# A change to a kernel

A Trainium2 kernel in raw Bass. Each change is traced through the code before it is run; then its result is given, and at the end why.

## The inputs

From the reference program:

~~~python
D_MODEL = 1024
BATCH = 1
SEQ = 1024
DEPTH = 1
N_META = 16
MIX_WIDTH = D_MODEL
ATTN_WIDTH = MIX_WIDTH // 2
POOL_WIDTH = MIX_WIDTH - ATTN_WIDTH
ATTN_HEAD_DIM = 64
ATTN_HEADS = ATTN_WIDTH // (2 * ATTN_HEAD_DIM)
ATTN_VALUE_DIM = 2 * ATTN_HEAD_DIM
POOL_WINDOWS = (2, 4, 8, 16)
POOL_GROUPS = len(POOL_WINDOWS)
POOL_GROUP_DIM = POOL_WIDTH // POOL_GROUPS
IN_WIDTH = 3 * ATTN_WIDTH + POOL_WIDTH
N_EXPERTS = 16
EXPERT_CAPACITY_FACTOR = 2
D_FF = 2048
ROPE_THETA = 10000.0
Q_BLOCK = 128
EPS = 1e-6
kernel_name = "hymba_diffattn_pool_ecmoe_block"
_drawn_inputs = setup_inputs
def setup_inputs(seed: int = 0) -> dict:
    key = jax.random.key(seed)
    ks = jax.random.split(key, 20)
    f32 = jnp.float32
    nrm = lambda k, shape, s: jax.random.normal(k, shape, f32) * s
    gain = lambda k, shape: 1.0 + 0.01 * jax.random.normal(k, shape, f32)
    return {
        "x": nrm(ks[0], (BATCH, SEQ, D_MODEL), 1.0),
        "meta_tokens": nrm(ks[1], (N_META, D_MODEL), 1.0),
        "ln1_g": gain(ks[2], (DEPTH, D_MODEL)),
        "w_in": nrm(ks[3], (DEPTH, D_MODEL, IN_WIDTH), D_MODEL ** -0.5),
        "q_norm_g": gain(ks[4], (DEPTH, ATTN_HEAD_DIM)),
        "k_norm_g": gain(ks[5], (DEPTH, ATTN_HEAD_DIM)),
        "lambda_q1": nrm(ks[6], (DEPTH, ATTN_HEAD_DIM), 0.1),
        "lambda_k1": nrm(ks[7], (DEPTH, ATTN_HEAD_DIM), 0.1),
        "lambda_q2": nrm(ks[8], (DEPTH, ATTN_HEAD_DIM), 0.1),
        "lambda_k2": nrm(ks[9], (DEPTH, ATTN_HEAD_DIM), 0.1),
        "subln_g": gain(ks[10], (DEPTH, ATTN_VALUE_DIM)),
        "pool_w": nrm(ks[11], (DEPTH, POOL_GROUPS, POOL_GROUP_DIM, POOL_GROUP_DIM), POOL_GROUP_DIM ** -0.5),
        "pool_scale": gain(ks[12], (DEPTH, POOL_WIDTH)),
        "w_out": nrm(ks[13], (DEPTH, MIX_WIDTH, D_MODEL), MIX_WIDTH ** -0.5),
        "ln2_g": gain(ks[14], (DEPTH, D_MODEL)),
        "w_router": nrm(ks[15], (DEPTH, D_MODEL, N_EXPERTS), D_MODEL ** -0.5),
        "w_gate": nrm(ks[16], (DEPTH, N_EXPERTS, D_MODEL, D_FF), D_MODEL ** -0.5),
        "w_up": nrm(ks[17], (DEPTH, N_EXPERTS, D_MODEL, D_FF), D_MODEL ** -0.5),
        "w_down": nrm(ks[18], (DEPTH, N_EXPERTS, D_FF, D_MODEL), D_FF ** -0.5),
    }
def setup_inputs(seed=0):
    import zlib
    import numpy as np
    out = dict(_drawn_inputs(seed))
    spreads = {}
    factors = {'ln1_g': 4.781,
     'q_norm_g': 8.0,
     'k_norm_g': 7.616,
     'lambda_q1': 11.607,
     'lambda_k2': 22.328,
     'subln_g': 64.0,
     'pool_scale': 21.987,
     'ln2_g': 18.195}
    for name, (base, spread) in spreads.items():
        noise = np.random.default_rng([zlib.crc32(name.encode()), seed]).standard_normal(out[name].shape)
        drawn = base * np.exp(spread * noise) if base else spread * noise
        out[name] = __import__('jax').numpy.asarray(drawn.astype(out[name].dtype))
    for name, factor in factors.items():
        out[name] = (out[name] * factor).astype(out[name].dtype)
    return out
~~~

## The kernel

This version passes the check below. Parts that the changes do not touch are left out, as marked.

~~~python
from contextlib import ExitStack
import numpy as np
import concourse.bass as bass
from concourse import mybir
F32 = mybir.dt.float32
F32R = mybir.dt.float32r
BF16 = mybir.dt.bfloat16
U32 = mybir.dt.uint32
I32 = mybir.dt.int32
ACT = mybir.ActivationFunctionType
ALU = mybir.AluOpType
AX = mybir.AxisListType
P = 128
# ... lines 14 to 16 left out
L = SEQ + META
KD = D // P
NT = -(-L // P)
HEADS = 4
DH = 64
DV = 2 * DH
GROUPS = 4
# ... lines 24 to 30 left out
SCALE = DH ** -0.5
ROWS = [min(P, L - P * t) for t in range(NT)]
CHUNK3 = [(3 * P * c, sum(ROWS[3 * c:3 * c + 3])) for c in range(NT // 3)]
OFF = (0, 348, 694)
WID = (348, 346, 346)
CHS, CHW = 346, 348
LS = 3 * CHW
KEY0 = [OFF[c] + P * j for c in range(3) for j in range(3)]
KEYS = [(P, P, WID[c] - 2 * P)[j] for c in range(3) for j in range(3)]
KPOS = [CHW * c + OFF[c] - CHS * c + P * j for c in range(3) for j in range(3)]
PADW = 8
LP = L + 2 * PADW
ROUNDS = -(-CAP // 8)
SLOT = 8 * 512
FT = FF // P
RAW, CUT = 4, 3
CG, CD = FF // 256, D // 256
CH = CG + CD
TILES = 2 * CH
SMALL = 204160
# ... lines 51 to 58 stand in the diff
def constants():
    c = np.zeros((P, C_END), np.float32)
# ... lines 61 to 67 stand in the diff
        count = np.minimum(t + w // 2, L) - np.maximum(t - w // 2, 0)
        edge = (w / count).astype(np.float32)
        c[:, C_EDGE + 16 * g:C_EDGE + 16 * g + 8] = edge[:8]
        c[:, C_EDGE + 16 * g + 8:C_EDGE + 16 * g + 16] = edge[-8:]
    half = DH // 2
    freq = np.float32(10000.0) ** (-np.arange(half, dtype=np.float32) / np.float32(half))
    ang = t.astype(np.float32)[None, :] * freq[p % half][:, None]
    c[:, C_COS:C_COS + L] = np.cos(ang)
    c[:, C_SIN:C_SIN + L] = np.sin(ang) * np.where(p % DH < half, -1.0, 1.0)[:, None]
    return c
def block_kernel(nc, x, meta_tokens, ln1_g, w_in, q_norm_g, k_norm_g, lambda_q1, lambda_k1,
# ... lines 79 to 82 left out
    parts = nc.dram_tensor("parts", [2 * HEADS, 2, P, L], F32, kind="Internal").ap()
    ctx = ExitStack()
    with ctx:
        def sem(name):
            return ctx.enter_context(nc.semaphore(name))
        base = -(-nc.sbuf_base // 64) * 64
        def at(name, offset, shape, dt=F32):
            return nc.alloc_sbuf_tensor_at(name, [P] + shape, dt, offset=base + offset)
# ... lines 91 to 93 left out
        v_hi = at("v_hi", 133248, [NT, HEADS * DV], F32R)
        v_lo = at("v_lo", 151680, [NT, HEADS * DV], F32R)
        trig_r = at("trig_r", 170112, [2 * L])
        tmp_r = at("tmp_r", 178432, [9 * CHW])
        stage = [at(f"stage{i}", 190976 + i * 2784, [2, CHW], F32R) for i in (0, 1)]
# ... lines 99 to 112 left out
        def cut(region, at, n, **how):
            part = region[:, at:at + n]
            return part.rearrange("p (a b) -> p a b", **how) if how else part
        def xt(t):
            return px_r[:, t * D:(t + 1) * D] if t < NT - 1 else x_last[:, :]
        hT = mix_r[:, :].rearrange("p (k t) -> p k t", k=KD)
        w_in_sb = [slot(s).rearrange("p (k n) -> p k n", k=KD) for s in range(4)]
        cosT, sinT = trig_r[:, 0:L], trig_r[:, L:2 * L]
# ... lines 121 to 127 stand in the diff
        mixT = hT
        w_out_sb = [w[:, :].rearrange("p (k n) -> p k n", k=KD) for w in w_out_r]
        hx = [cut(out_r, i * D, D) for i in (0, 1)]
        h2 = [cut(out_r, (2 + i) * D, D) for i in (0, 1)]
        hn = [cut(out_r, (4 + i) * D, D) for i in (0, 1)]
        hnT = [cut(out_r, (6 + i) * D, D, a=KD) for i in (0, 1)]
        g2 = out_r[:, 8 * D:9 * D]
        affT = trig_r[0:E, D:D + L]
        lgT = tmp_r[0:E, 0:NT * P]
        lg = cut(tmp_r, NT * P, NT * E, a=NT)
        mv, mif, mi = (tmp_r[0:E, at:at + 8 * ROUNDS] for at in (1500, 1700, 1900))
# ... lines 139 to 157 left out
        xg_r, xgx_r, y_r, yx_r = (next_at(n, [D]) for n in ("xg", "xgx", "y", "yx"))
        xg, xgx, y_sb, yx_sb = xg_r[:, :], xgx_r[0:CAPX, :], y_r[:, :], yx_r[0:CAPX, :]
        assert place[0] <= SMALL
        nc_rest = [SMALL]
        def sb(name, shape, dt=F32):
            here = nc_rest[0]
            nc_rest[0] += -(-int(np.prod(shape[1:])) * 4 // 32) * 32
            return nc.alloc_sbuf_tensor_at(name, shape, dt, offset=base + here)
# ... lines 166 to 172 stand in the diff
        wr = sb("wr", [P, KD, E])
        g1 = sb("g1", [P, KD])
        gq = sb("gq", [P, 2])
        sg = sb("sg", [P, 2])
        psc = sb("psc", [P, GROUPS])
        lamv = sb("lamv", [P, 4, DH])
        lamj = sb("lamj", [P, DH])
        lam = sb("lam", [P, 5])
# ... lines 181 to 196 left out
        s_cst, s_trig, s_par, s_lam, s_g2 = (sem(n) for n in ("s_cst", "s_trig", "s_par", "s_lam", "s_g2"))
        s_x = [sem(f"s_x{t}") for t in range(NT)]
        s_win = [sem(f"s_win{j}") for j in range(4)]
        s_small = sem("s_small")
        s_wout = [sem("s_wout0"), sem("s_wout1")]
        s_stage = [sem("s_stage0"), sem("s_stage1")]
        s_stk = [sem("s_stk0"), sem("s_stk1")]
        v_lo_ready = sem("v_lo_ready")
        eps_set, pad_set = sem("eps_set"), sem("pad_set")
        ssq, var_ready, std_ready, xs_ready, xtr, hT_ready = (
            sem(n) for n in ("ssq", "var_ready", "std_ready", "xs_ready", "xtr", "hT_ready"))
        proj_done, proj_taken, ms_done, sw_done, rt_ready, qk_ready, sq_ready = (
            sem(n) for n in ("proj_done", "proj_taken", "ms_done", "sw_done", "rt_ready", "qk_ready",
                             "sq_ready"))
        dve_chain, pool_chain, pads_set, win_ready, pool_d = (
            sem(n) for n in ("dve_chain", "pool_chain", "pads_set", "win_ready", "pool_d"))
# ... lines 213 to 218 stand in the diff
        osq, oms, ort, o_ready = sem("osq"), sem("oms"), sem("ort"), sem("o_ready")
        s_half, h_ready = sem("s_half"), sem("h_ready")
        s_hx, s_hp = [sem("s_hx0"), sem("s_hx1")], [sem("s_hp0"), sem("s_hp1")]
        wo_done, h2_ready, ssq2, var2, std2, hn_ready, hn_tr, hnT_ready, rout_done, lgT_ready = (
            sem(n) for n in ("wo_done", "h2_ready", "ssq2", "var2", "std2", "hn_ready", "hn_tr",
                             "hnT_ready", "rout_done", "lgT_ready"))
        s_sums, s_table = [sem("s_sums0"), sem("s_sums1")], [sem("s_table0"), sem("s_table1")]
        lg_tr, lg_sub, lg_exp, aff_ready, aff_tr, ids_ready, ids_tr, route_ready = (
            sem(n) for n in ("lg_tr", "lg_sub", "lg_exp", "aff_ready", "aff_tr", "ids_ready",
                             "ids_tr", "route_ready"))
        s_w = [[sem(f"s_w{i}{h}") for h in (0, 1)] for i in range(RAW)]
        gidx_set, s_gath, s_gathx, xg_tr, xh_ready, xl_ready = (
            sem(n) for n in ("gidx_set", "s_gath", "s_gathx", "xg_tr", "xh_ready", "xl_ready"))
        hi_ready, lo_ready, tile_done, part_ready, gu_ready, silu_ready, ahi_ready = (
            sem(n) for n in ("hi_ready", "lo_ready", "tile_done", "part_ready", "gu_ready", "silu_ready",
                             "ahi_ready"))
        a_pool, a_mul, a_dve, ypart_ready, y_ready, y_tr, y_taken, gcur_set = (
            sem(n) for n in ("a_pool", "a_mul", "a_dve", "ypart_ready", "y_ready", "y_tr", "y_taken", "gcur_set"))
        sidx_set, s_scat, s_scatx, s_out = (sem(n) for n in ("sidx_set", "s_scat", "s_scatx", "s_out"))
        STEPS = HEADS * NT
        TURNS = STEPS + 3
        TRIOS = STEPS // 3
        half_turns = {s: n for n, s in enumerate([s for s in range(3, TURNS) if s % 3 < 2][:2 * NT])}
        b7_use = {}
        for s in range(TURNS):
            if s in half_turns:
                b7_use["half", half_turns[s]] = len(b7_use)
# ... lines 246 to 256 stand in the diff
            sp.dma_start(cst[:], consts[:, 0:C_COS]).then_inc(s_cst, 16)
            for t in range(NT):
                if t == 0:
                    sp.dma_start(xt(0)[0:META, :], meta_tokens).then_inc(s_x[0], 16)
                    sp.dma_start(xt(0)[META:P, :], x[0, 0:P - META, :]).then_inc(s_x[0], 16)
                else:
                    a = P * t - META
                    sp.dma_start(xt(t)[0:ROWS[t], :], x[0, a:a + ROWS[t], :]).then_inc(s_x[t], 16)
            with nc.allow_non_contiguous_dma(reason="small parameters"):
                sp.dma_start(g1[:], ln1_g.rearrange("o (k p) -> p (o k)", p=P)).then_inc(s_par, 16)
                for m in range(2):
                    at = slice(DH * m, DH * m + DH)
# ... lines 269 to 272 left out
            for j in (2, 3, 0, 1):
                sp.dma_start(w_in_sb[j], w_in[0].rearrange("(k p) n -> p k n", p=P)[:, :, 512 * j:512 * j + 512]
                             ).then_inc(s_win[j], 16)
                if j == 2:
                    sp.dma_start(trig_r[:], consts[:, C_COS:C_END]).then_inc(s_trig, 16)
# ... lines 278 to 286 left out
            for i in range(6 * HEADS):
                n, c = i // 3, i % 3
                sp.wait_ge(qk_ready, i + 1)
                sp.dma_start(parts[n, :, :, OFF[c]:OFF[c] + WID[c]].rearrange("a p t -> p a t"),
                             stage[i % 2][:, :, 0:WID[c]].bitcast(F32)).then_inc(s_stage[i % 2], 16)
            sp.wait_ge(proj_done, ITEMS)
            load_w_out(0)
            sp.wait_ge(pool_done, 3 * GROUPS)
# ... lines 295 to 359 left out
        def _(pool):
            steps = [0]
            def link(ins):
                steps[0] += 1
                ins.then_inc(pool_chain, 1)
                pool.wait_ge(pool_chain, steps[0])
            pool.memset(eps[:], EPS).then_inc(eps_set, 1)
            pool.wait_ge(xtr, NT)
            for g in range(GROUPS):
                pool.memset(pbuf[:, g, 0:PADW], 0.0).then_inc(pads_set, 1)
                pool.memset(pbuf[:, g, PADW + L:LP], 0.0).then_inc(pads_set, 1)
            pool.wait_ge(pads_set, 2 * GROUPS)
            n = 0
            for g in range(GROUPS):
                pool.wait_ge(proj_taken, G0 + 3 * (g + 1))
                src = pbuf[:, g, :]
                for lv in range(g + 1):
                    reach = 2 ** g - 2 ** lv if lv else 2 ** g - 1
                    lo, hi = PADW - reach, PADW + L + reach
                    a, b = (1, 0) if lv == 0 else (2 ** (lv - 1), 2 ** (lv - 1))
                    if lv == 0 and g:
                        pool.wait_ge(pool_d, g)
                    dst = lev[n % 2]
                    ins = pool.tensor_tensor(dst[:, lo:hi], src[:, lo - a:hi - a], src[:, lo + b:hi + b], ALU.add)
                    if lv < g:
                        link(ins)
                    src = dst
                    n += 1
                ins.then_inc(win_ready, 1)
            def load_heads(h):
                for i in (0, 1):
                    pool.wait_ge(s_stage[i], 16 * 3 * (h + 1))
                for half in range(2):
                    at = slice(DH * half, DH * half + DH)
                    for m in range(2):
                        pool.dma_start(stk[h % 2][at, m, 0:2, :],
# ... lines 396 to 402 stand in the diff
            load_heads(2)
            pool.wait_ge(scores, 4 * NT)
            load_heads(3)
            def gather(e):
                pool.tensor_copy(gidx[:, 0:1], idx[:, 0, bass.ds(e, 1)]).then_inc(gidx_set, 1)
                pool.tensor_copy(gidx[0:CAPX, 1:2], idx[0:CAPX, 1, bass.ds(e, 1)]).then_inc(gidx_set, 1)
                pool.wait_ge(gidx_set, 2)
                pool.indirect_dma_start(xg, None, table, bass.IndirectOffsetOnAxis(ap=gidx[:, 0:1], axis=0)
# ... lines 411 to 414 left out
            def scatter(e, first):
# ... lines 416 to 422 left out
                pool.indirect_dma_start(sums, bass.IndirectOffsetOnAxis(ap=sidx[:, 0:1], axis=0), y_sb, None,
                                        compute_op=ALU.add).then_inc(s_scat, 16)
                pool.indirect_dma_start(sums, bass.IndirectOffsetOnAxis(ap=sidx[0:CAPX, 1:2], axis=0), yx_sb, None,
                                        compute_op=ALU.add).then_inc(s_scatx, 16)
                pool.sem_clear(sidx_set)
            for t in range(NT):
# ... lines 429 to 431 left out
                pool.tensor_tensor(hx[b][0:R, :], hx[b][0:R, :], hp_r[b][0:R, :], ALU.add).then_inc(h_ready, 1)
# ... lines 433 to 435 left out
            def hidden(e, c, first=False):
# ... lines 437 to 440 left out
                pool.tensor_tensor(act_f[c % 2][:], silu[c % 2][:], up, ALU.mult).then_inc(a_pool, 1)
                pool.tensor_tensor(a_bf[:, 2 * c:2 * c + 2, :], silu[c % 2][:], up, ALU.mult).then_inc(a_pool, 1)
                pool.wait_ge(ahi_ready, CG * e + c + 1)
                pool.tensor_tensor(a_hl[:, 2 * c:2 * c + 2, CAP:2 * CAP], act_f[c % 2][:],
                                   a_hl[:, 2 * c:2 * c + 2, 0:CAP].bitcast(F32), ALU.subtract).then_inc(a_pool, 1)
# ... lines 446 to 467 left out
        def _(act):
# ... lines 469 to 481 left out
            def rope_root(i):
                act.wait_ge(ms_done, i + 1)
                if i >= 2:
                    act.wait_ge(qk_ready, i - 1)
                W = WID[i % 3]
                act.activation(rt[i % 2][:, 0:W], PS[:, 4 + i % 2, 0:W], ACT.Sqrt, bias=eps[:, 0:1]).then_inc(rt_ready, 1)
            act.wait_ge(s_par, 16 * 7)
            for t in range(NT):
                act.wait_ge(proj_done, t + 1)
                act.activation(v_hi[0:KEYS[t], t, :], PS[0:KEYS[t], t % 4, :], ACT.Copy).then_inc(proj_taken, 1)
            for n in range(3 * GROUPS):
                i, g, c = G0 + n, n // 3, n % 3
                act.wait_ge(proj_done, i + 1)
                act.activation(pbuf[:, g, PADW + OFF[c]:PADW + OFF[c] + WID[c]], PS[:, i % 4, 0:WID[c]], ACT.Copy
                               ).then_inc(proj_taken, 1)
            for i in range(6 * HEADS):
                n, W, bank = i // 3, WID[i % 3], (Q0 + i) % 4
                act.wait_ge(proj_done, Q0 + i + 1)
                if i >= 2:
                    act.wait_ge(ms_done, i - 1)
                act.activation(sq[i % 2][:, 0:W], PS[:, bank, 0:W], ACT.Square).then_inc(sq_ready, 1)
                if i >= 3:
                    act.wait_ge(qk_ready, i - 2)
                    act.wait_ge(sw_done, 4 * (i - 2))
                act.activation(qg[i % 3][:, 0:W], PS[:, bank, 0:W], ACT.Identity, scale=gq[:, n % 2:n % 2 + 1]
                               ).then_inc(proj_taken, 1)
                if i:
                    rope_root(i - 1)
                if i >= 2:
                    act.wait_ge(qk_ready, i - 1)
                act.wait_ge(proj_taken, Q0 + i + 1)
                half = DH // 2
                for b in range(P // half):
                    src, dst = slice(half * b, half * b + half), slice(half * (b ^ 1), half * (b ^ 1) + half)
                    act.activation(qs_r[i % 2][dst, 0:W], qg[i % 3][src, 0:W], ACT.Copy).then_inc(sw_done, 1)
# ... lines 517 to 519 left out
            def exps(s, m):
# ... lines 521 to 527 left out
                act.activation(p[0:R, :].rearrange("p (c t) -> p c t", c=3), PS[0:R, 3 * m:3 * m + 3, 0:CHW], ACT.Exp,
# ... lines 529 to 535 left out
            def take_hi(s, b):
                R, col = ROWS[s % NT], (s % 3) * P
                act.wait_ge(tr_done, 3 * s + b + 1)
                if s % 3 == 0 and s:
                    act.wait_ge(pv_third, s - 3 + b + 1)
                act.activation(aT_hi[:, 3 * b:3 * b + 3, col:col + R],
                               PS[:, 6, 0:3 * P].rearrange("p (n r) -> p n r", n=3)[:, :, 0:R], ACT.Copy).then_inc(tr_hi, 1)
            def take_pv(j):
                h, at = j // 3, 3 * P * (j % 3)
                N = sum(ROWS[3 * (j % 3):3 * (j % 3) + 3])
                act.wait_ge(pv_third, 3 * j + 3)
                act.activation(mixT[:, h, at:at + N], PS[:, 7, 0:N], ACT.Copy).then_inc(b7_taken, 1)
            def take_pool(n):
                g, c = n // 3, n % 3
                act.wait_ge(pool_done, n + 1)
                act.activation(mixT[:, HEADS + g, OFF[c]:OFF[c] + WID[c]], PS[:, n % 4, 0:WID[c]], ACT.Identity,
# ... lines 552 to 558 left out
            for n in range(3 * GROUPS):
                take_pool(n)
            def square_o(j):
                at, W = CHUNK3[j // HEADS]
                if j >= 2:
                    act.wait_ge(oms, j - 1)
                act.activation(o_sq[j % 2][:, 0:W], mixT[:, j % HEADS, at:at + W], ACT.Square).then_inc(osq, 1)
            def root_o(j):
                W = CHUNK3[j // HEADS][1]
                act.wait_ge(oms, j + 1)
                if j >= 2:
                    act.wait_ge(o_ready, j - 1)
                act.activation(o_rt[j % 2][:, 0:W], PS[:, o_bank(j), 0:W], ACT.Sqrt, bias=eps[:, 0:1]).then_inc(ort, 1)
            for i in (0, 1):
                act.wait_ge(s_stage[i], 16 * 3 * HEADS)
            for s in range(TURNS):
                turn = 0 <= s - 2 < STEPS
                if turn:
                    take_hi(s - 2, 0)
                if s < STEPS:
                    exps(s, 0)
                if turn:
                    take_hi(s - 2, 1)
                if 0 <= s - 1 < STEPS:
                    scale_map1(s - 1)
                if s < STEPS:
# ... lines 585 to 599 stand in the diff
                act.wait_ge(hn_tr, t + 1)
                if t >= 2:
                    act.wait_ge(rout_done, t - 1)
                act.activation(hnT[t % 2][:, :, 0:R], two_banks(4).rearrange("p (k r) -> p k r", k=KD)[:, :, 0:R],
                               ACT.Copy).then_inc(hnT_ready, 1)
            def take_logits(t):
                R = ROWS[t]
                act.wait_ge(rout_done, t + 1)
# ... lines 608 to 616 stand in the diff
                if t >= 2:
                    act.wait_ge(s_table[b], 16 * (t // 2))
                    act.wait_ge(hn_tr, t - 1)
                act.activation(hn[b][0:R, :], h2[b][0:R, :], ACT.Square, accum_out=st2[0:R, 0, t:t + 1]).then_inc(ssq2, 1)
                act.wait_ge(var2, t + 1)
                act.activation(st2[0:R, 2, t:t + 1], st2[0:R, 1, t:t + 1], ACT.Sqrt).then_inc(std2, 1)
                if t:
                    take_logits(t - 1)
# ... lines 625 to 710 left out
        def _(dve):
            steps = [0]
            def count(ins):
                steps[0] += 1
                ins.then_inc(dve_chain, 1)
                return steps[0]
            def link(ins):
                dve.wait_ge(dve_chain, count(ins))
            def scale_rows(t):
                R = ROWS[t]
                dve.wait_ge(std_ready, t + 1)
                link(dve.reciprocal(st[0:R, 3, t:t + 1], st[0:R, 2, t:t + 1]))
                dve.tensor_scalar(xt(t)[0:R, :], xt(t)[0:R, :], st[0:R, 3, t:t + 1], None, ALU.mult).then_inc(xs_ready, 1)
            def take_xt(t):
                R = ROWS[t]
                dve.wait_ge(xtr, t + 1)
                for b in range(2):
                    gain = g1[:, 4 * b:4 * b + 4].unsqueeze(2).broadcast_to([P, 4, R])
                    dve.tensor_tensor(hT[:, 4 * b:4 * b + 4, P * t:P * t + R],
                                      PS[:, 2 * (t % 2) + b, :].rearrange("p (k r) -> p k r", k=4)[:, :, 0:R],
                                      gain, ALU.mult).then_inc(hT_ready, 1)
            for t in range(NT + 2):
                if t < NT:
                    R = ROWS[t]
                    dve.wait_ge(ssq, t + 1)
                    dve.tensor_scalar(st[0:R, 1, t:t + 1], st[0:R, 0, t:t + 1], 1.0 / D, EPS, ALU.mult, ALU.add
# ... lines 737 to 743 left out
            for t in range(NT):
                R = KEYS[t]
                dve.wait_ge(proj_taken, t + 1)
                dve.tensor_tensor(v_lo[0:R, t, :], PS[0:R, t % 4, :], v_hi[0:R, t, :].bitcast(F32), ALU.subtract
                                  ).then_inc(v_lo_ready, 1)
            dve.wait_ge(s_lam, 64)
            for m in range(2):
                ins = dve.tensor_tensor_reduce(lamj[:], lamv[:, 2 * m, :], lamv[:, 2 * m + 1, :], 1.0, 0.0,
                                               ALU.mult, ALU.add, lam[:, m:m + 1])
                ins.then_inc(lam_dot, 1)
                dve.wait_ge(lam_dot, m + 1)
            dve.tensor_scalar(sg[:, 1:2], sg[:, 0:1], 1.0 - LAM_INIT, None, ALU.mult)
            def pool_diff(g):
                w = WINDOWS[g]
                s = lev[(sum(range(g + 2)) - 1) % 2]
                dve.wait_ge(win_ready, g + 1)
                for a, b in ((PADW, 0), (PADW + L - 8, 8)):
                    link(dve.tensor_tensor(s[:, a:a + 8], s[:, a:a + 8], edge[:, g, b:b + 8], ALU.mult))
                dve.scalar_tensor_tensor(out=pbuf[:, g, PADW:PADW + L], in0=s[:, PADW:PADW + L], scalar=1.0 / w,
                                         in1=pbuf[:, g, PADW:PADW + L], op0=ALU.mult, op1=ALU.subtract
                                         ).then_inc(pool_d, 1)
            dve.wait_ge(s_trig, 16)
# ... lines 766 to 783 stand in the diff
            link(dve.tensor_tensor(lam[:, 4:5], lam[:, 2:3], lam[:, 3:4], ALU.subtract))
            link(dve.tensor_scalar(lam[:, 4:5], lam[:, 4:5], LAM_INIT, None, ALU.add))
            def row_max(s, m):
                R = ROWS[s % NT]
                dve.wait_ge(scores, 2 * s + m + 1)
                return count(dve.tensor_reduce(mx[0:R, s % 2, m:m + 1], PS[0:R, 3 * m:3 * m + 3, 0:CHW], AX.XY, ALU.max))
            def exp_bias(s, m, max_done):
                R, b = ROWS[s % NT], s % 2
                dve.wait_ge(dve_chain, max_done)
                dve.tensor_scalar(nb[0:R, b, m:m + 1], mx[0:R, b, m:m + 1], -SCALE, None, ALU.mult).then_inc(nb_ready, 1)
            def twice_counted(s):
                R, b = ROWS[s % NT], s % 2
                dve.wait_ge(exp_done, 2 * s + 2)
                for m, p in enumerate((probs_a[s % 3], probs_b[b])):
                    twice = p[0:R, :].rearrange("p (c t) -> p c t", c=3)[:, 1:3, 0:2]
                    done = count(dve.tensor_reduce(zs[0:R, b, 1, m:m + 1], twice, AX.XY, ALU.add))
                return done
            def row_sums(s, twice_done):
                R, b = ROWS[s % NT], s % 2
                dve.wait_ge(dve_chain, twice_done)
                link(dve.tensor_tensor(zs[0:R, b, 2, :], zs[0:R, b, 0, :], zs[0:R, b, 1, :], ALU.subtract))
                return count(dve.reciprocal(zs[0:R, b, 3, :], zs[0:R, b, 2, :]))
            def map1_factor(s, recip_done):
                R, b = ROWS[s % NT], s % 2
                dve.wait_ge(dve_chain, recip_done)
                dve.tensor_tensor(rl[0:R, b:b + 1], zs[0:R, b, 3, 1:2], lam[0:R, 4:5], ALU.mult).then_inc(rl_ready, 1)
            def difference(s):
                R, b = ROWS[s % NT], s % 2
                dve.wait_ge(map1_ready, s + 1)
                dve.scalar_tensor_tensor(out=probs_a[s % 3][0:R, :], in0=probs_a[s % 3][0:R, :],
                                         scalar=zs[0:R, b, 3, 0:1], in1=probs_b[b][0:R, :],
                                         op0=ALU.mult, op1=ALU.subtract).then_inc(diff_ready, 1)
            def take_lo(s, b):
                R, col = ROWS[s % NT], (s % 3) * P
                dve.wait_ge(tr_hi, 3 * s + b + 1)
                dve.tensor_tensor(aT_lo[:, 3 * b:3 * b + 3, col:col + R],
                                  PS[:, 6, 0:3 * P].rearrange("p (n r) -> p n r", n=3)[:, :, 0:R],
                                  aT_hi[:, 3 * b:3 * b + 3, col:col + R].bitcast(F32), ALU.subtract).then_inc(tr_lo, 1)
            def scale_o(j):
                at, W = CHUNK3[j // HEADS]
                o = mixT[:, j % HEADS, at:at + W]
                dve.wait_ge(ort, j + 1)
                link(dve.reciprocal(o_rt[j % 2][:, 0:W], o_rt[j % 2][:, 0:W]))
                dve.scalar_tensor_tensor(out=o, in0=o, scalar=sg[:, 1:2], in1=o_rt[j % 2][:, 0:W],
                                         op0=ALU.mult, op1=ALU.mult).then_inc(o_ready, 1)
            for s in range(TURNS):
                new, last, turn = s < STEPS, 0 <= s - 1 < STEPS, 0 <= s - 2 < STEPS
# ... lines 831 to 838 left out
                if turn:
                    take_lo(s - 2, 0)
                if last:
                    map1_factor(s - 1, recip_done)
                if new:
                    exp_bias(s, 1, row_max(s, 1))
                if turn:
                    take_lo(s - 2, 1)
                if last:
# ... lines 848 to 861 stand in the diff
                    dve.wait_ge(s_sums[b], 16 * (t // 2))
                dve.tensor_tensor(h2[b][0:R, :], two_banks(2 * b, R), hx[b][0:R, :], ALU.add).then_inc(h2_ready, 1)
                dve.wait_ge(ssq2, t + 1)
                dve.tensor_scalar(st2[0:R, 1, t:t + 1], st2[0:R, 0, t:t + 1], 1.0 / D, EPS, ALU.mult, ALU.add
                                  ).then_inc(var2, 1)
                dve.wait_ge(std2, t + 1)
                link(dve.reciprocal(st2[0:R, 3, t:t + 1], st2[0:R, 2, t:t + 1]))
                dve.scalar_tensor_tensor(out=hn[b][0:R, :], in0=h2[b][0:R, :], scalar=st2[0:R, 3, t:t + 1],
                                         in1=g2[0:R, :], op0=ALU.mult, op1=ALU.mult).then_inc(hn_ready, 1)
            dve.wait_ge(lg_tr, 1)
            lp = PS[:, 7, 0:NT * E].rearrange("p (t e) -> p t e", t=NT)
            link(dve.tensor_reduce(sm[:, 0, :], lp, AX.X, ALU.max))
            dve.tensor_tensor(lg, lp, sm[:, 0, :].unsqueeze(2).broadcast_to([P, NT, E]), ALU.subtract).then_inc(lg_sub, 1)
            dve.wait_ge(lg_exp, 1)
            link(dve.tensor_reduce(sm[:, 1, :], lg, AX.X, ALU.add))
            link(dve.reciprocal(sm[:, 2, :], sm[:, 1, :]))
            dve.tensor_tensor(lg, lg, sm[:, 2, :].unsqueeze(2).broadcast_to([P, NT, E]), ALU.mult).then_inc(aff_ready, 1)
            dve.wait_ge(aff_tr, 1)
            link(dve.tensor_copy(affT, PS[0:E, 0:3, :].rearrange("p b n -> p (b n)")[:, 0:L]))
            for r in range(ROUNDS):
                best = mv[:, 8 * r:8 * r + 8]
                link(dve.max(best, affT))
                link(dve.max_index(mi[:, 8 * r:8 * r + 8], best, affT))
                if r < ROUNDS - 1:
                    link(dve.match_replace(affT, best, affT, -1.0))
            dve.tensor_copy(mif, mi).then_inc(ids_ready, 1)
            dve.wait_ge(ids_tr, 1)
            for n, (dst, rows) in enumerate(((idx[:, 0, :], P), (gat[:, 0, :], P), (idx[0:CAPX, 1, :], CAPX),
                                             (gat[0:CAPX, 1, :], CAPX))):
                dve.tensor_copy(dst, PS[0:rows, 4, n * E:(n + 1) * E]).then_inc(route_ready, 1)
            def cut_lo(e, c, h):
                cols = slice(2048 * h, 2048 * h + 2048)
                dve.wait_ge(hi_ready, TILES * e + 2 * c + h + 1)
                dve.tensor_tensor(w_lo[c % CUT][:, cols], raw[c % RAW][:, cols], w_hi[c % CUT][:, cols].bitcast(F32),
                                  ALU.subtract).then_inc(lo_ready, 1)
            def sum_gu(e, n, first=False):
# ... lines 898 to 905 left out
                dve.tensor_tensor(gu[c % 2][:, n % 2, :, :], PS[:, 2 * (n % 2):2 * (n % 2) + 2, 0:CAP], low_sum[n % 2][:],
                                  ALU.add).then_inc(gu_ready, 1)
            def last_hidden(e):
# ... lines 909 to 912 left out
                dve.tensor_tensor(act_f[c % 2][:], silu[c % 2][:], up, ALU.mult).then_inc(a_mul, 1)
                dve.tensor_tensor(a_bf[:, 2 * c:2 * c + 2, :], silu[c % 2][:], up, ALU.mult)
                dve.wait_ge(ahi_ready, CG * e + c + 1)
                dve.tensor_tensor(a_hl[:, 2 * c:2 * c + 2, CAP:2 * CAP], act_f[c % 2][:],
                                  a_hl[:, 2 * c:2 * c + 2, 0:CAP].bitcast(F32), ALU.subtract).then_inc(a_dve, 1)
            def sum_y(e, t, first=False):
# ... lines 919 to 921 left out
                dve.tensor_tensor(yT[:, t, :], PS[:, 4 + t % 2, 0:CAP], ypart[t % 2][:], ALU.add).then_inc(y_ready, 1)
            def take_x(e, b):
                n = min(3, KD - 3 * b)
                ks = slice(3 * b, 3 * b + n)
                src = PS[:, 6 + b % 2, 0:n * CAP].rearrange("p (k c) -> p k c", k=n)
                dve.wait_ge(xh_ready, 3 * e + b + 1)
                dve.tensor_tensor(x_hl[:, ks, CAP:2 * CAP], src, x_hl[:, ks, 0:CAP].bitcast(F32), ALU.subtract
# ... lines 929 to 965 left out
        def _(pe):
# ... lines 967 to 976 left out
            def stats(i):
                W = WID[i % 3]
# ... lines 979 to 981 left out
                pe.matmul(PS[:, 4 + i % 2, 0:W], blk_mean, sq[i % 2][:, 0:W], start=True, stop=True).then_inc(ms_done, 1)
            def bank_free(i):
                if i >= 4:
                    pe.wait_ge(proj_taken, i - 3)
# ... lines 986 to 997 left out
            pe.wait_ge(pads_set, 2 * GROUPS)
            for n in range(3 * GROUPS):
                i, g, c = G0 + n, n // 3, n % 3
                bank_free(i)
                for k in range(KD):
                    ins = pe.matmul(PS[:, i % 4, 0:WID[c]], w_in_sb[3][:, k, P * g:P * g + P],
                                    hT[:, k, OFF[c]:OFF[c] + WID[c]], start=k == 0, stop=k == KD - 1)
                ins.then_inc(proj_done, 1)
            for i in range(6 * HEADS):
# ... lines 1007 to 1009 left out
                bank_free(Q0 + i)
                for k in range(KD):
                    ins = pe.matmul(PS[:, (Q0 + i) % 4, 0:WID[c]], w_in_sb[n % 2][:, k, P * (n // 2):P * (n // 2) + P],
                                    hT[:, k, OFF[c]:OFF[c] + WID[c]], start=k == 0, stop=k == KD - 1)
# ... lines 1014 to 1016 left out
            stats(6 * HEADS - 1)
            def score(s, m):
# ... lines 1019 to 1024 left out
                for c in range(3):
                    for n in range(2):
                        ins = pe.matmul(PS[0:R, 3 * m + c, 0:CHW], stk[b][:, m, n, P * q:P * q + R],
                                        stk[b][:, m, 2, CHS * c:CHS * c + CHW], start=n == 0, stop=n == 1)
# ... lines 1029 to 1054 left out
            def pool_product(n):
# ... lines 1056 to 1059 left out
                pe.matmul(PS[:, n % 4, 0:WID[c]], poolw[:, g, :], pbuf[:, g, PADW + OFF[c]:PADW + OFF[c] + WID[c]],
                          start=True, stop=True).then_inc(pool_done, 1)
            def half_product(n, ks):
                t, half = n // 2, n % 2
                if ks[0] == HEADS:
                    bank7_free(("half", n))
                    if n < 2:
                        pe.wait_ge(s_wout[half], 16)
                for k in ks:
                    ins = pe.matmul(PS[0:ROWS[t], 7, :], mixT[:, k, P * t:P * t + ROWS[t]], w_out_sb[half][:, k, :],
                                    start=k == HEADS, stop=k == KD - 1)
                if ks[-1] == KD - 1:
                    ins.then_inc(half_done, 1)
# ... lines 1073 to 1079 stand in the diff
            pe.wait_ge(proj_taken, ITEMS)
            for n in range(3 * GROUPS):
                pool_product(n)
            pe.wait_ge(qk_ready, 6 * HEADS)
            pe.wait_ge(pool_taken, 3 * GROUPS)
            score(0, 0)
            score(0, 1)
            for s in range(TURNS):
                turn = 0 <= s - 2 < STEPS
                if turn:
# ... lines 1090 to 1094 left out
                if turn:
# ... lines 1096 to 1100 left out
                if turn:
                    transposes(s - 2, 2)
                if s + 1 < STEPS:
                    score(s + 1, 0)
                    score(s + 1, 1)
                if s % 3 == 1 and s >= 4:
                    pv((s - 4) // 3, 0)
                for j in early_subln.get(s, ()):
# ... lines 1109 to 1114 stand in the diff
                pe.wait_ge(hn_ready, t + 1)
                if t:
                    pe.wait_ge(hnT_ready, t)
                for k in range(KD):
                    ins = pe.transpose(PS[:, 4 + k // 4, (k % 4) * P:(k % 4) * P + R],
                                       hn[t % 2][0:R, k * P:(k + 1) * P], ident[0:R, 0:R])
                ins.then_inc(hn_tr, 1)
            def router(t):
                R = ROWS[t]
                pe.wait_ge(hnT_ready, t + 1)
                if t:
                    pe.wait_ge(lgT_ready, t)
                for k in range(KD):
                    ins = pe.matmul(PS[0:E, 6, 0:R], wr[:, k, :], hnT[t % 2][:, k, 0:R], start=k == 0, stop=k == KD - 1)
                ins.then_inc(rout_done, 1)
# ... lines 1130 to 1135 stand in the diff
                    for k in range(HEADS):
                        ins = pe.matmul(PS[0:R, 2 * (t % 2) + half, :], mixT[:, k, P * t:P * t + R],
                                        w_out_sb[half][:, k, :], start=k == 0, stop=k == HEADS - 1)
                    if half == 0 and t:
                        hn_transposes(t - 1)
# ... lines 1141 to 1148 stand in the diff
            pe.wait_ge(pad_set, 1)
            for t in range(NT):
                ins = pe.transpose(PS[:, 7, t * E:(t + 1) * E], lgT[:, P * t:P * t + P], ident[0:E, 0:E])
            ins.then_inc(lg_tr, 1)
            pe.wait_ge(h2_ready, NT)
            pe.wait_ge(aff_ready, 1)
            for t in range(NT):
                ins = pe.transpose(PS[0:E, t // 4, (t % 4) * P:(t % 4) * P + P], lg[:, t, :], ident)
# ... lines 1157 to 1175 left out
            def gate_up(e, n, early=False):
# ... lines 1177 to 1183 left out
                for h in range(2):
                    bank = 2 * f + h
                    hi, lo = (w[c % CUT][:, 2048 * h:2048 * h + 2048].rearrange("p (k n) -> p k n", k=KD)
                              for w in (w_hi, w_lo))
                    for k in range(KD):
                        pe.matmul(PS[:, bank, 0:2 * CAP], hi[:, k, f * P:(f + 1) * P], x_hl[:, k, :],
                                  start=k == 0, stop=False, skip_group_check=True)
                    for k in range(KD):
                        ins = pe.matmul(PS[:, bank, 0:CAP], lo[:, k, f * P:(f + 1) * P], x_bf[:, k, :],
                                        start=False, stop=k == KD - 1, skip_group_check=True)
                ins.then_inc(tile_done, 1)
            def down(e, t, ks, early=False):
# ... lines 1196 to 1205 left out
                hi, lo = (w[c % CUT][:, :].rearrange("p (k n) -> p k n", k=FT) for w in (w_hi, w_lo))
                for k in ks:
                    pe.matmul(PS[:, 4 + t % 2, 0:2 * CAP], hi[:, k, f0:f0 + P], a_hl[:, k, :],
                              start=k == 0, stop=False, skip_group_check=True)
                for k in ks:
                    ins = pe.matmul(PS[:, 4 + t % 2, 0:CAP], lo[:, k, f0:f0 + P], a_bf[:, k, :],
# ... lines 1212 to 1266 left out
~~~

## The check

Each version is built for the chip and then run in the instruction-level simulator with its race detector on. The run must end, and the outputs must be finite and agree with the reference within bounds. A version can fail by a data race, a semaphore race, a deadlock, NaN or inf, wrong values, a read of memory that it has not written, or a refusal by the build. The simulator fills memory that was never written with NaN and refuses most reads of bytes that still belong to an earlier tile. The race detector takes semaphore waits and drains, with what follows from them, as order. Queue order serves between TensorE's matmuls and transposes, except in the row-tile case below; on another engine it does not order a compute instruction's write after an earlier compute instruction's read, whatever the distance. It also counts as data races, when nothing orders them, two engines on one PSUM bank and 32-partition quadrant, reads included; two matmuls from different row tiles of one tiling mode into one bank and quadrant; and two Pool instructions in which different Q7 cores both read or both write the same 16 partitions, the cores being counted from each operand's start partition. A wait on an engine's compute instruction covers its earlier compute instructions. Most reads of SBUF or PSUM bytes last written under another tensor's name are refused, padding included.

## Change 1, to the kernel above

~~~diff
--- before.py
+++ after.py
@@ -51,8 +51,8 @@
 G0 = NT
 Q0 = G0 + 3 * GROUPS
 ITEMS = Q0 + 6 * HEADS
-C_ID, C_BLK, C_SWAP, C_ONE = 0, P, 2 * P, 3 * P
-C_EDGE = 4 * P
+C_ID, C_BLK, C_ONE = 0, P, 2 * P
+C_EDGE = 3 * P
 C_COS = C_EDGE + GROUPS * 16
 C_SIN = C_COS + L
 C_END = C_SIN + L
@@ -61,7 +61,6 @@
     p = np.arange(P)
     c[p, C_ID + p] = 1.0
     c[:, C_BLK:C_BLK + P] = (p[:, None] // DH == p[None, :] // DH) / DH
-    c[p, C_SWAP + (p ^ (DH // 2))] = 1.0
     c[:, C_ONE:C_ONE + P] = 1.0 / DV
     t = np.arange(L)
     for g, w in enumerate(WINDOWS):
@@ -121,7 +120,9 @@
         sq = [tmp_r[:, i * CHW:(i + 1) * CHW] for i in (0, 1)]
         qg = [tmp_r[:, i * CHW:(i + 1) * CHW] for i in (2, 3, 4)]
         rt = [tmp_r[:, i * CHW:(i + 1) * CHW] for i in (5, 6)]
-        ta, tb = (tmp_r[:, i * CHW:(i + 1) * CHW] for i in (7, 8))
+        ta = [tmp_r[:, 7 * CHW:8 * CHW], at("ta1", 200576, [CHW])[:, :]]
+        tb = tmp_r[:, 8 * CHW:9 * CHW]
+        whole = at("whole", 201984, [CHW])
         qs_r = [at(f"qs{i}", off, [CHW]) for i, off in ((0, 197760), (1, 199168))]
         pbuf = cut(px_r, 0, GROUPS * LP, a=GROUPS)
         lev = [px_r[:, (GROUPS + i) * LP:(GROUPS + i + 1) * LP] for i in (0, 1)]
@@ -166,7 +167,6 @@
         cst = sb("cst", [P, C_COS])
         ident = cst[:, C_ID:C_ID + P]
         blk_mean = cst[:, C_BLK:C_BLK + P]
-        swap = cst[:, C_SWAP:C_SWAP + P]
         dv_mean = cst[:, C_ONE:C_ONE + P]
         edge = cst[:, C_EDGE:C_COS].rearrange("p (g c) -> p g c", g=GROUPS)
         poolw = sb("poolw", [P, GROUPS, P])
@@ -213,6 +213,7 @@
         lam_dot, lam_exp, lam_ready = sem("lam_dot"), sem("lam_exp"), sem("lam_ready")
         scores, nb_ready, exp_done, diff_ready, tr_done, tr_hi, tr_lo = (
             sem(n) for n in ("scores", "nb_ready", "exp_done", "diff_ready", "tr_done", "tr_hi", "tr_lo"))
+        cos_ready, hi_staged = sem("cos_ready"), sem("hi_staged")
         rl_ready, map1_ready = sem("rl_ready"), sem("map1_ready")
         pv_third, pool_done, pool_taken, half_done, b7_taken = (
             sem(n) for n in ("pv_third", "pool_done", "pool_taken", "half_done", "b7_taken"))
@@ -246,11 +247,10 @@
             if s % 3 == 1 and s >= 4:
                 b7_use["pv", (s - 4) // 3] = len(b7_use)
         assert len(b7_use) == TRIOS + 2 * NT
-        early_subln = {STEPS: (0, 1), STEPS + 1: (2,), STEPS + 2: (3,)}
+        early_subln = {STEPS: (0, 1), STEPS + 1: (2, 3), STEPS + 2: (4, 5)}
+        LATE = 7
         def o_bank(j):
-            return j if j < HEADS else 7
-        subln_turns = {t: range(2 * HEADS - 4 + 2 * (t - 1), 2 * HEADS - 4 + 2 * (t - 1) + 2) for t in (1, 2, 3, 4)}
-        assert [j for t in subln_turns for j in subln_turns[t]] == list(range(HEADS, 3 * HEADS))
+            return j % 6 if j < LATE else 7
         block = ctx.enter_context(nc.Block())
         @block.sync
         def _(sp):
@@ -396,7 +396,26 @@
                                      parts[2 * h, :, DH * m:DH * m + DH, :].rearrange("a p t -> p a t")).then_inc(s_stk[h % 2], 16)
                     pool.dma_start(stk[h % 2][at, :, 2, :],
                                  parts[2 * h + 1, half].rearrange("(m p) t -> p m t", m=2)).then_inc(s_stk[h % 2], 16)
-            load_heads(0)
+            def cosines(i):
+                W, at = WID[i % 3], slice(OFF[i % 3], OFF[i % 3] + WID[i % 3])
+                pool.wait_ge(proj_taken, Q0 + i + 1)
+                if i >= 2:
+                    pool.wait_ge(qk_ready, i - 1)
+                pool.tensor_tensor(ta[i % 2][:, 0:W], qg[i % 3][:, 0:W], cosT[:, at], ALU.mult).then_inc(cos_ready, 1)
+            pool.wait_ge(s_trig, 16)
+            cosines(0)
+            for i in range(6 * HEADS):
+                W = WID[i % 3]
+                if i + 1 < 6 * HEADS:
+                    cosines(i + 1)
+                pool.wait_ge(hi_staged, i + 1)
+                if i:
+                    pool.wait_ge(qk_ready, i)
+                link(pool.tensor_tensor(whole[:, 0:W], ta[i % 2][:, 0:W], rt[i % 2][:, 0:W], ALU.mult))
+                pool.tensor_tensor(stage[i % 2][:, 1, 0:W], whole[:, 0:W], stage[i % 2][:, 0, 0:W].bitcast(F32),
+                                   ALU.subtract).then_inc(qk_ready, 1)
+                if i == 9:
+                    load_heads(0)
             pool.wait_ge(proj_done, ITEMS)
             load_heads(1)
             pool.wait_ge(scores, 2 * NT)
@@ -585,15 +604,20 @@
                     exps(s, 1)
                 if s in half_turns:
                     take_half(half_turns[s])
+                if turn:
+                    take_hi(s - 2, 2)
+                if s % 3 == 2 and s >= 5:
+                    take_pv((s - 5) // 3)
+                for j in early_subln.get(s - 1, ()):
+                    root_o(j)
                 for j in early_subln.get(s, ()):
                     if j == 0:
                         act.wait_ge(b7_taken, b7_use["pv", 3 * (HEADS - 1)] + 1)
                     square_o(j)
-                    root_o(j)
-                if turn:
-                    take_hi(s - 2, 2)
-                if s % 3 == 2 and s >= 5:
-                    take_pv((s - 5) // 3)
+            for j in early_subln[STEPS + 2]:
+                root_o(j)
+            square_o(LATE - 1)
+            root_o(LATE - 1)
             act.wait_ge(b7_taken, len(b7_use))
             def take_hn(t):
                 R = ROWS[t]
@@ -608,9 +632,10 @@
                 act.activation(lgT[:, P * t:P * t + R], PS[0:E, 6, 0:R], ACT.Copy).then_inc(lgT_ready, 1)
             for t in range(NT):
                 R, b = ROWS[t], t % 2
-                for j in subln_turns.get(t, ()):
-                    square_o(j)
-                    root_o(j)
+                if LATE + t < 3 * HEADS:
+                    square_o(LATE + t)
+                if t and LATE + t - 1 < 3 * HEADS:
+                    root_o(LATE + t - 1)
                 if t:
                     take_hn(t - 1)
                 act.wait_ge(h2_ready, t + 1)
@@ -766,18 +791,18 @@
             for i in range(6 * HEADS):
                 W = WID[i % 3]
                 at = slice(OFF[i % 3], OFF[i % 3] + W)
-                hi, lo = (stage[i % 2][:, n, 0:W] for n in (0, 1))
+                dve.wait_ge(sw_done, 4 * i + 4)
+                dve.wait_ge(cos_ready, i + 1)
+                if i:
+                    dve.wait_ge(hi_staged, i)
+                link(dve.tensor_tensor(tb[:, 0:W], qs_r[i % 2][:, 0:W], sinT[:, at], ALU.mult))
                 dve.wait_ge(rt_ready, i + 1)
+                count(dve.tensor_tensor(ta[i % 2][:, 0:W], ta[i % 2][:, 0:W], tb[:, 0:W], ALU.add))
                 link(dve.reciprocal(rt[i % 2][:, 0:W], rt[i % 2][:, 0:W]))
-                dve.tensor_tensor(ta[:, 0:W], qg[i % 3][:, 0:W], cosT[:, at], ALU.mult)
-                dve.wait_ge(sw_done, 4 * i + 4)
-                link(dve.tensor_tensor(tb[:, 0:W], qs_r[i % 2][:, 0:W], sinT[:, at], ALU.mult))
-                link(dve.tensor_tensor(ta[:, 0:W], ta[:, 0:W], tb[:, 0:W], ALU.add))
                 if i >= 2:
                     dve.wait_ge(s_stage[i % 2], 16 * (i // 2))
-                link(dve.tensor_tensor(hi, ta[:, 0:W], rt[i % 2][:, 0:W], ALU.mult))
-                link(dve.tensor_tensor(tb[:, 0:W], ta[:, 0:W], rt[i % 2][:, 0:W], ALU.mult))
-                dve.tensor_tensor(lo, tb[:, 0:W], hi.bitcast(F32), ALU.subtract).then_inc(qk_ready, 1)
+                dve.tensor_tensor(stage[i % 2][:, 0, 0:W], ta[i % 2][:, 0:W], rt[i % 2][:, 0:W], ALU.mult
+                                  ).then_inc(hi_staged, 1)
                 if i % 5 == 4 and i // 5 < GROUPS:
                     pool_diff(i // 5)
             dve.wait_ge(lam_exp, 1)
@@ -848,14 +873,16 @@
                     difference(s - 1)
                 if turn:
                     take_lo(s - 2, 2)
-                for j in early_subln.get(s, ()):
+                for j in early_subln.get(s - 1, ()):
                     scale_o(j)
+            for j in (*early_subln[STEPS + 2], LATE - 1):
+                scale_o(j)
             dve.memset(lgT[:, L:NT * P], 0.0).then_inc(pad_set, 1)
             dve.wait_ge(s_g2, 16)
             for t in range(NT):
                 R, b = ROWS[t], t % 2
-                for j in subln_turns.get(t, ()):
-                    scale_o(j)
+                if t and LATE + t - 1 < 3 * HEADS:
+                    scale_o(LATE + t - 1)
                 dve.wait_ge(wo_done, t + 1)
                 dve.wait_ge(h_ready, t + 1)
                 if t >= 2:
@@ -1073,7 +1100,7 @@
             def mean_o(j):
                 W = CHUNK3[j // HEADS][1]
                 pe.wait_ge(osq, j + 1)
-                if j > HEADS:
+                if j == 6 or j > LATE:
                     pe.wait_ge(ort, j)
                 pe.matmul(PS[:, o_bank(j), 0:W], dv_mean, o_sq[j % 2][:, 0:W], start=True, stop=True).then_inc(oms, 1)
             pe.wait_ge(s_small, 32)
@@ -1109,6 +1136,7 @@
                     if j == 0:
                         pe.wait_ge(exp_done, 2 * STEPS)
                     mean_o(j)
+            mean_o(LATE - 1)
             pe.wait_ge(b7_taken, len(b7_use))
             def hn_transposes(t):
                 R = ROWS[t]
@@ -1130,6 +1158,8 @@
             for t in range(NT):
                 R = ROWS[t]
                 pe.wait_ge(o_ready, HEADS * (t // 3 + 1))
+                if t == 0:
+                    pe.wait_ge(ort, LATE)
                 if t >= 2:
                     pe.wait_ge(h2_ready, t - 1)
                 for half in range(2):
@@ -1141,8 +1171,8 @@
                 ins.then_inc(wo_done, 1)
                 if t:
                     router(t - 1)
-                for j in subln_turns.get(t + 1, ()):
-                    mean_o(j)
+                if LATE + t < 3 * HEADS:
+                    mean_o(LATE + t)
             hn_transposes(NT - 1)
             router(NT - 1)
             pe.wait_ge(lgT_ready, NT)
~~~

### Trace

1. Hunks in order.
   - Constants: `C_SWAP` goes and `C_EDGE` becomes `3 * P`. `cst` shrinks by 128 columns, and the `swap` view is removed.
   - SBUF: `ta` becomes a pair, the second being `ta1` at 200576. `tb` stays in `tmp_r`. `whole` is new at 201984.
   - Semaphores: `cos_ready` and `hi_staged` are new.
   - Subln schedule: `early_subln` grows to (0,1),(2,3),(4,5), `LATE = 7`, and `o_bank` is `j % 6` below 7. `subln_turns` is gone.
   - Pool: `cosines(i)`, `whole` and the low half of `stage` move here. `qk_ready` is now incremented by Pool. `load_heads(0)` moves inside the loop at `i == 9`.
   - ACT: `root_o` lags `square_o`, with late items in the t loop.
   - DVE: the rope loop loses the cosine product and the low part, and waits on `cos_ready` and `hi_staged`. `scale_o` is shifted.
   - PE: `mean_o` waits change, with `mean_o(LATE - 1)`, a `wait_ge(ort, LATE)` at t = 0, and the late means.

2. Space of the new tensors.
   - A row of `CHW` = 348 floats is 1392 bytes.
   - `qs1` runs 199168 to 200560, `ta1` 200576 to 201968, `whole` 201984 to 203376.
   - `SMALL` is 204160, so `whole` ends 784 bytes below it. `cst` lies above `SMALL` and shrank.
   - Both new names are written before being read: `ta1` by `cosines`, `whole` by the linked product.
   - Which other tensors share those bytes is in left-out lines. The offsets printed as numbers do not clash.

3. Are the Pool operands legal? `cosines` reads `qg` and `cosT`, both SBUF, and writes SBUF. The other two products read `ta`, `rt`, `whole` and `stage`, also SBUF. The Trainium skill's PSUM page forbids GpSimd any PSUM operand, and none appears here. All operands start at partition 0, so each core stays on its own 16 partitions.

4. Are the rope buffers reused safely, supposing the loop runs?
   - `cosines(2)` overwrites `ta[0]` after `qk_ready >= 1`. That comes after Pool's read of `ta[0]` in item 0, which followed `hi_staged >= 1` and hence DVE's accesses.
   - ACT overwrites `qg[0]` at item 3 after `qk_ready >= 1`, and the increment follows `cosines(0)` on Pool.
   - `rt[0]` is rewritten by `rope_root(2)` after `qk_ready >= 1`, which follows Pool's use of it.
   - `tb` at item i is written after `hi_staged >= i`, and the add that read it precedes that increment.
   - The in-place `count(...)` add is covered by the wait of the following `link(reciprocal)`, since a wait on an engine's compute instruction covers its earlier compute instructions.
   - Data order inside the loop is sound.

5. Can the loop start? The first DVE trip, i = 0, meets `dve.wait_ge(sw_done, 4 * i + 4)`, that is 4, from ACT. ACT reaches it: item 0 takes `proj_taken` to Q0+1 and copies four blocks into `qs_r[0]`, with no `qk_ready` wait for i < 2. Next comes `dve.wait_ge(cos_ready, i + 1)`, that is 1. The only increment of `cos_ready` is in `cosines`, first called by `cosines(0)` on Pool. What stands before that call in Pool's stream?

6. Pool's stream in order:
   - the `eps` memset, `wait_ge(xtr, NT)`, the pad memsets;
   - the window loop `for g in range(GROUPS)`;
   - the definitions of `load_heads` and `cosines`;
   - `pool.wait_ge(s_trig, 16)`, then `cosines(0)`.

   The window loop is not in any hunk. By hand:
   - g = 0: `wait_ge(proj_taken, G0 + 3)`, then lv = 0. The test `if lv == 0 and g` is false, so no wait. One add into `lev[0]`, and `win_ready` goes to 1.
   - g = 1: `wait_ge(proj_taken, G0 + 6)`, then lv = 0 with g true, so `pool.wait_ge(pool_d, 1)`.

   `cosines(0)` is behind this wait, and behind those for 2 and 3.

7. Who raises `pool_d` to 1? Only the `scalar_tensor_tensor` in `pool_diff` on DVE carries `.then_inc(pool_d, 1)` in the printed code. `pool_diff` is called at the foot of the rope loop: `if i % 5 == 4 and i // 5 < GROUPS: pool_diff(i // 5)`. The trips are i = 4, 9, 14, 19 for g = 0, 1, 2, 3. So `pool_d` becomes 1 only after DVE has finished trips 0 to 4.

8. Could `pool_diff(0)` be called sooner elsewhere? DVE text from the definition of `pool_diff` through `dve.wait_ge(s_trig, 16)` to the rope loop is fully printed, and no call stands there. Left-out lines 737 to 743 belong to the loop before the definition. Hence the first call is at i = 4.

9. The cycle closes:
   - DVE at i = 0 waits on `cos_ready >= 1`, with `cos_ready` at 0.
   - Pool increments `cos_ready` only after passing `pool_d >= 1` at g = 1.
   - DVE increments `pool_d` only after i = 4, and is held at i = 0.

   Each engine's waits stand in its own stream in program order, and nothing else increments either semaphore. Previously DVE computed the cosine product itself, so it reached i = 4 without needing Pool beyond `win_ready >= 1`. The moved work brought in the back edge. No timing avoids it.

10. What runs before the stop? ACT goes on to `rope_root(0)` and `rope_root(1)`. At item 2, `sq` and its `ms_done` wait pass, `proj_taken` advances, then `if i >= 2: act.wait_ge(qk_ready, i - 1)` stops at 1. PE stalls on its banks, and SP stalls at `qk_ready >= 1`. Are there earlier races? The only new access before the stall is none on Pool, and none on DVE, since its first rope product follows the `cos_ready` wait. ACT's early writes to `sq`, `qg`, `rt` and `qs_r` are unchanged.

11. The rest, briefly. Subln banks: j = 6 reuses bank 0 after `ort >= 6`, which covers j = 0's root. Bank 7 is first used at j = 7, after the `b7_taken` wait. At t = 0 the output product into banks 0 and 1 follows `ort >= 7`, past the last early root. `mean_o(7)` needs `osq >= 8`, which ACT supplies in its t = 0 trip before its `h2_ready` wait. `scale_o(7)` at t = 1 precedes `o_ready >= 8` at t = 3. No second fault stands out, and this part is never reached.

12. Weighing: the cross-wait of Pool at g = 1 and DVE at i = 0 is certain on every schedule and comes early. No refusal by the build shows in the printed lines, and no race precedes the stall. The forecast is a deadlock, with Pool held on `pool_d` and DVE on `cos_ready`.

Verdict before the run: it deadlocks (chance of passing: 3 in 100).

### Result

The version deadlocked.

~~~text
DeadlockException: Deadlock detected!
simulate(): machine quiescent with 8 timeline(s) still parked — deadlock:
  Core 0: PL waits for DVE, DVE waits for PL.
  The program has branches, so an instruction said to be still to come may never run.
  Core 0: PL is stuck at I-497 (TensorTensor, kernel.py:383): pool_d (Sem145) is 0 and must be >= 1. DVE I-3282 (TensorScalarPtr, kernel.py:787) would add 1, but comes 34 instructions after I-3227, where DVE is stuck; 3 more instructions would add to it.
  Core 0: DVE is stuck at I-3227 (TensorTensor, kernel.py:798): cos_ready (Sem156) is 0 and must be >= 1. PL I-518 (TensorTensor, kernel.py:404) would add 1, but comes 12 instructions after I-497, where PL is stuck; 23 more instructions would add to it.
  Core 0: SP is stuck at I-167 (DMACopy, kernel.py:290): qk_ready (Sem139) is 0 and must be >= 1. PL I-524 (TensorTensor, kernel.py:415) would add 1, but comes 15 instructions after I-497, where PL is stuck; 23 more instructions would add to it.
  Core 0: ACT is stuck at I-1175 (EventSemaphore, just before kernel.py:535): qk_ready (Sem139) is 0 and must be >= 1. PL I-524 (TensorTensor, kernel.py:415) would add 1, but comes 15 instructions after I-497, where PL is stuck; 23 more instructions would add to it.
  Core 0: PE is stuck at I-5653 (EventSemaphore, just before kernel.py:1009): sq_ready (Sem140) is 3 and must be >= 4. ACT I-1182 (Activation, kernel.py:521) would add 1, but comes 6 instructions after I-1175, where ACT is stuck; 20 more instructions would add to 
~~~

## Trying a fix

Steps 5 to 9 found it: Pool at `pool_d` (Sem145) 0 of 1, DVE at `cos_ready` (Sem156) 0 of 1. SP and ACT starve on `qk_ready`, PE on `sq_ready`; the message is cut there. The `pool_diff` calls must precede DVE's first `cos_ready` wait, since Pool runs every window before `cosines(0)`.

~~~diff
--- before.py
+++ after.py
@@ -788,4 +788,6 @@
                                          in1=pbuf[:, g, PADW:PADW + L], op0=ALU.mult, op1=ALU.subtract
                                          ).then_inc(pool_d, 1)
+            for g in range(GROUPS):
+                pool_diff(g)
             dve.wait_ge(s_trig, 16)
             for i in range(6 * HEADS):
@@ -804,6 +806,4 @@
                 dve.tensor_tensor(stage[i % 2][:, 0, 0:W], ta[i % 2][:, 0:W], rt[i % 2][:, 0:W], ALU.mult
                                   ).then_inc(hi_staged, 1)
-                if i % 5 == 4 and i // 5 < GROUPS:
-                    pool_diff(i // 5)
             dve.wait_ge(lam_exp, 1)
             link(dve.tensor_tensor(lam[:, 4:5], lam[:, 2:3], lam[:, 3:4], ALU.subtract))
~~~

Pool and DVE now alternate: `win_ready` g+1, then `pool_d` g+1, for four groups. The windows need only `proj_taken` up to Q0, which ACT reaches without any rope result. Then `cosines(0)` runs and DVE enters its loop. Counts and space are unchanged. The remaining risk is a fault behind the old stall, in the rope loop or the reordered subln part; by the printed waits both hold, but their left-out lines and shared bytes are unseen. Chance of passing: 85 in 100.

The patched version passed the check.

The run confirms that the cycle is gone and nothing behind it fails the check; the patched version was not run on a chip. The patch cures the fault but orders more than needed. "must precede" is too broad: Pool needs `pool_d` only up to 3, so `pool_diff(3)` could stay at trip 19. Given up beyond need is only the place of `pool_diff(3)` among DVE's rope trips: with Pool's stream as it stands, all four windows and the first three differences must come before `cosines(0)`. No other printed place shows the slip.

## Why change 1 failed

The deciding rule comes from code and message: a wait holds back everything later on its engine, so Pool and DVE cannot each wait for a semaphore that the other raises later in its own stream.

The same window loop stood in the passing kernel. There DVE formed the cosine product itself, so it reached trip 4 without Pool's rope work.

A chip would hang too (not run): the Trainium skill's page "Debugging Trainium Hangs" names an unsatisfiable set of semaphore waits as a cause.

The trace in hindsight. The forecast was right, and for the right cause. Steps 6 to 9 decided it.

One statement is false. Step 10 says "PE stalls on its banks". The message has PE waiting on `sq_ready`, because ACT stopped in item 2 after three squares.

The message confirms where Pool, DVE, SP and ACT stop. The failing run did not reach what steps 2, 4 and 11 argue about shared bytes, rope buffers and the subln order. The patched version ran through all of it and passed, so the check found no fault there.

To carry over. When a change moves work to another engine, check what already stands ahead of it in that engine's stream: an earlier wait there must not need a step that now depends on the moved work.
